# Two-layer hybrid backbone: attention, retention and a sixteen-expert feed-forward

A Trainium2 kernel in Tile, and a series of changes to it. Each change is traced through the code, then its result is given.

The kernel runs two layers, each a mixer (attention, retention, router) followed by `moe`, which loops over sixteen experts. Most of SBUF is handed out as 25 slots of 128x2048 by `Slots`; `Halves` cuts slots into two 1024-column halves, and while `hf.hold` is set freed halves are recycled without returning the slot. For each expert a gather brings 80 rows (64 latent, 16 context) into a half, `turned_x` turns and modulates them, `gate_up` runs eight weight steps, `turned_act` turns the activation into `aTs`, and `down` runs four more before a gated scatter-add into `acc` (the last expert's rows are added in `combine` instead). The work is skewed by one expert: `turned_act` and `down` for expert `e - 1` are written in the pass of expert `e`, while `Ahead` prefetches weights into free slots. Semaphores and slot waits are derived from the tile accesses in code order.

## The inputs

The reference program's inputs, by name, type and shape:

~~~text
x_prompt: float32 [1, 128, 1024]
x_sample: float32 [1, 512, 1024]
cache_attn_a_k: float32 [1, 2, 128, 2, 64]
cache_attn_a_v: float32 [1, 2, 128, 2, 64]
cache_attn_b_k: float32 [1, 2, 128, 4, 64]
cache_attn_b_v: float32 [1, 2, 128, 4, 64]
state_ret: float32 [1, 2, 2, 4, 64, 64]
c: float32 [1, 1024]
c_ctx: float32 [1024]
w_ada: float32 [2, 1024, 6144]
b_ada: float32 [2, 6144]
w_in: float32 [2, 1024, 2560]
w_out: float32 [2, 1024, 1024]
attn_sink: float32 [2, 8]
na_rpb: float32 [2, 4, 15, 31]
ret_decay: float32 [2, 2, 4]
ret_gn: float32 [2, 256]
ln1_g: float32 [2, 1024]
ln1_b: float32 [2, 1024]
ln2_g: float32 [2, 1024]
ln2_b: float32 [2, 1024]
w_router: float32 [2, 1024, 16]
w_gate_up: float32 [2, 16, 1024, 2048]
w_down: float32 [2, 16, 1024, 1024]
~~~

## The kernel

This version passes the check below. Parts that the changes do not touch are left out, as marked.

~~~python
import math
from contextlib import ExitStack
import numpy as np
import concourse.bass as bass
import concourse.tile as tile
from concourse import mybir
from concourse.bass import IndirectOffsetOnAxis
from concourse._compat import with_exitstack
F32 = mybir.dt.float32
F32R = mybir.dt.float32r
I32 = mybir.dt.int32
U32 = mybir.dt.uint32
AF = mybir.ActivationFunctionType
ALU = mybir.AluOpType
AX = mybir.AxisListType
DEPTH = 2
DM = 1024
NLAT = 512
NCTX = 128
NTOK = NLAT + NCTX
NT = NTOK // 128
HD = 64
NE = 16
CAPL = 64
CAPC = 16
CAP = CAPL + CAPC
ALPHA = (2 * DEPTH) ** 0.25
EPS = 1e-6
NEG = -1e30
GRID_W = 64
ROWS = 8
C_ID, C_SEL, C_N, C_REV, C_OFF, C_END = 0, 128, 136, 138, 266, 267
T_COS, T_SIN, T_M1, T_M2 = 0, 512, 1024, 1536
E_SUM = 9
KL = 9
KF = 4
NX = 2
GC = 1
ZL = 5
PO = 4
PT_ = 4
ZA = 1
AV = 2
EM = 1
EA = 4
LF = 2
SL = 2
SP_ = 4
MA = "00110011"
KS = 0
KE = [4, 4, 4, 5, 5, 5, 6, 6, 6]
RA = 2
RB = 1
RC = 1
RD = 2
WB = 1
OR1 = ["C0", "C1", "L0", "H0", "C2", "L1", "H1", "S0", "C3", "L2", "H2", "T0", "S1", "C4", "L3", "H3", "T1", "S2", "L4", "H4", "T2", "T3", "S3", "T4", "S4"]
OR2 = ["C0", "C1", "L0", "C2", "L1", "C3", "L2", "C4", "L3", "L4"]
RS = 0
XG = 0
PG = 0
YK = 2
RX = 2
PA = "ap"
PQ = "ap"
ST = 1
YO = 3
YS = 1
PR = "ro"
PGS = "gs"
NR = 1
WG = 1
WO = "0101"
PZ = "orz"
PY = "oz"
PI = 2
NQ = 2
YT = [8, 8, 8, 8, 3]
W1 = 1
ZS = 0
BG = [1, 1, 1, 1, 1, 1, 1, 1, 1, 2, 1, 2, 1, 2, 1, 1, 1, 1, 1, 1, 1, 1, 1, 1, 1, 1, 1, 1, 1, 1, 1, 1, 1, 1, 1, 1, 1, 1, 1, 1, 1, 1, 1, 1, 1, 1, 1, 1]
RZ = 0
WF = 1
NG = 0
SPN = 1
RE = 1
WN = 4
NI = 1
IP = 1
IN = "12355"
IW = 1
SQ = "S"
IE = "GG"
AA = 1
QG = 0
XF = 2
WK = 0
MF = "VAVAVVVV"
MC = "VVVVGGGG"
CN = 1
WS = 0
GA = 2
CP = 0
NB = 0
P2 = "ABACA"
CA = 0
TD = 1
PB = "ABABA"
SG = "0"
HG = "10000"
N_SLOTS = 25
KO = 1
MP = 2
TA = 5
TX = (1, 0)
AH_P = 1
KP = 2
KQ = 5
TX_ = 2
TK = 256
WP = 2
GP = 4
class Slots:
    def __init__(self, pool, n):
        self.pool, self.free_, self.n = pool, list(range(n)), 0
        self.of = {}
    def get(self, dt=F32, what="t"):
        i = self.free_.pop(0)
        self.n += 1
        t = self.pool.tile([128, 2048], dt, tag=f"s{i}", name=f"{what}_{self.n}")
        self.of[id(t)] = (i, t)
        return t
    def again(self, t, dt, what):
        self.free_.insert(0, self.of.pop(id(t))[0])
        return self.get(dt, what)
    def free(self, *ts):
        for t in ts:
            self.free_.append(self.of.pop(id(t))[0])
class Halves:
    def __init__(self, sl):
        self.sl, self.spare, self.of, self.hold = sl, {}, {}, False
    def get(self, dt=F32, what="h"):
        if self.spare.get(dt):
            t, i = self.spare[dt].pop(0)
        else:
            t, i = self.sl.get(dt, what), 0
            self.spare.setdefault(dt, []).append((t, 1))
        v = t[:, 1024 * i:1024 * i + 1024]
        self.of[id(v)] = (v, t, i, dt)
        return v
    def free(self, *vs):
        for v in vs:
            _, t, i, dt = self.of.pop(id(v))
            other = [x for x in self.spare.get(dt, []) if x[0] is t]
            if other and not self.hold:
                self.spare[dt].remove(other[0])
                self.sl.free(t)
            else:
                self.spare.setdefault(dt, []).append((t, i))
    def release(self):
        self.hold = False
        for dt, v in self.spare.items():
            for t, _ in [x for x in v if x[1] == 0]:
                if (t, 1) in [(y[0], y[1]) for y in v if y[0] is t]:
                    v[:] = [x for x in v if x[0] is not t]
                    self.sl.free(t)
class Ahead:
    def __init__(self, sl, ld):
        self.sl, self.ld, self.todo, self.have, self.spare, self.n, self.first = sl, ld, [], [], None, 0, None
    def add(self, aps):
        self.todo += aps
    def load(self):
        t = self.sl.get(F32, "w")
        if self.n > 0:
            self.n -= 1
            self.first(t, self.todo.pop(0))
        else:
            self.ld(t, self.todo.pop(0))
        self.have.append(t)
    def fill(self, n, keep):
        while self.todo and len(self.have) < n and len(self.sl.free_) > keep:
            self.load()
    def next(self):
        if not self.have:
            self.load()
        return self.have.pop(0)
def drain(g):
    while True:
        try:
            next(g)
        except StopIteration as r:
            return r.value
def run_all(order, **gens):
    while gens:
        for g in order:
            if g in gens:
                try:
                    next(gens[g])
                except StopIteration:
                    del gens[g]
                else:
                    yield
@with_exitstack
def hybrid_backbone_kernel(ctx: ExitStack, tc: tile.TileContext, a: dict):
    nc = tc.nc
    PS = bass.MemoryType.PSUM
    fx = ctx.enter_context(tc.tile_pool(name="fx", bufs=1))
    sm = ctx.enter_context(tc.tile_pool(name="sm", bufs=2))
    slp = ctx.enter_context(tc.tile_pool(name="slp", bufs=1))
    ps = ctx.enter_context(tc.tile_pool(name="ps", bufs=2, space=PS))
    dr = ctx.enter_context(tc.tile_pool(name="dr", bufs=1, space=bass.MemoryType.DRAM))
    sl = Slots(slp, N_SLOTS)
    hf = Halves(sl)
    def psA():
        return ps.tile([128, 512], F32, tag="A", name="pA", bufs=4)
    def psB():
        return ps.tile([128, 512], F32, tag="B", name="pB", bufs=2)
    def psC():
        return ps.tile([128, 512], F32, tag="C", name="pC", bufs=2)
    pieces, wslots, m0, m1 = {}, [], [], []
    def open_work():
        wslots[:] = [sl.get(F32, "work") for _ in range(2)]
        v = [x[:, 512 * i:512 * i + 512] for x in wslots for i in range(4)]
        pieces.update({"w": v[0:4], "wr": v[4:6], "wt": v[6:8]})
    def less_work():
        sl.free(wslots.pop())
        v = pieces["w"]
        pieces.update({"w": v[0:2], "wt": v[2:4]})
    def close_work():
        sl.free(*wslots)
        pieces.clear()
    def work(tag="w"):
        p = pieces[tag].pop(0)
        pieces[tag].append(p)
        return p
    V, S, G, T = nc.vector, nc.scalar, nc.gpsimd, nc.tensor
    queue = [nc.sync]
    def ld(out, in_):
        return queue[0].dma_start(out, in_)
    st = nc.sync.dma_start
    def f32(x):
        return x.bitcast(F32)
    ahead = Ahead(sl, ld)
    def ahead_layer(l):
        ahead.add([a["win"][l, ci] for ci in (2, 0, 1, 3, 4, 5, 8, 7, 6, 9)])
        ahead.add([a["wout"][l, k // 2, k % 2] for k in range(4)])
        for e in range(NE + 1):
            if e < NE:
                ahead.add([a["wgu"][l, e, 128 * ko:128 * ko + 128] for ko in range(8)])
            if e > 0:
                ahead.add([a["wdn"][l, e - 1, k] for k in range(4)])
    ahead_layer(0)
    def weights(n, keep, parts=1, after=None, E=V, s_after=None):
# ... lines 254 to 257 left out
        else:
            hi = sl.get(F32R, "wh")
            ahead.fill(n, keep)
            raw = ahead.next()
            lo = sl.again(ahead.spare, F32R, "wl") if ahead.spare is not None else sl.get(F32R, "wl")
            ahead.spare = raw
        if s_after is not None:
            for i in range(parts):
                w = 2048 // parts
                s = slice(w * i, w * i + w)
                with tc.issue_after(s_after):
                    S.activation(hi[:, s], raw[:, s], AF.Copy)
                with tc.issue_after(after):
                    E.tensor_tensor(lo[:, s], raw[:, s], f32(hi[:, s]), op=ALU.subtract)
        elif after is not None:
            with tc.issue_after(after):
                split(hi, lo, raw, parts, E)
# ... lines 275 to 279 left out
    lo_op, hi_op = [], []
    def split(hi, lo, src, parts=1, E=V):
        w = src.shape[-1] // parts
        for i in range(parts):
            s = (Ellipsis, slice(w * i, w * i + w)) if parts > 1 else (Ellipsis,)
            hi_op[:] = [S.activation(hi[s], src[s], AF.Copy)]
            lo_op[:] = [E.tensor_tensor(lo[s], src[s], f32(hi[s]), op=ALU.subtract)]
    def mm3(out, lh, ll, rh, rl, first, last):
        T.matmul(out, lh, rh, start=first, stop=False)
        T.matmul(out, lh, rl, start=False, stop=False)
        T.matmul(out, ll, rh, start=False, stop=last)
    def mm3x2(pairs):
        for x, y, first, last in ((0, 0, True, False), (0, 1, False, False), (1, 0, False, True)):
            for out, lh, ll, rh, rl in pairs:
                T.matmul(out, (lh, ll)[x], (rh, rl)[y], start=first, stop=last)
    def copy(i, out, in_):
        if i % 2:
            V.tensor_copy(out, in_)
        else:
            S.activation(out, in_, AF.Copy)
    cst = fx.tile([128, C_END], F32, name="cst")
    ld(cst, a["cst"])
    ident = cst[:, C_ID:C_ID + 128]
    par = fx.tile([128, 40], F32, name="par")
    ld(par, a["par"])
    sink = par[:, 0:16].rearrange("p (l h) -> p l h", l=2)
    cT = fx.tile([128, 16], F32, name="cT")
    ld(cT, a["cT"])
    cE = fx.tile([128, 41], F32, name="cE")
    V.memset(cE, math.e)
    aff2 = [fx.tile([128, 32], F32, name=f"aff{i}") for i in range(2)]
    for i in range(2):
        V.memset(aff2[i], 0.0)
    selc = fx.tile([32, 2, 32], F32, name="selc")
    V.memset(selc, 0.0)
    half = fx.tile([128, 8], F32, name="half")
    V.memset(half, -0.5)
    def expo(out, x, n):
        return G.tensor_tensor(out, cE[:x.shape[0], :n], x, op=ALU.pow)
    pool_last, dve_last = [], []
    def rsqrt(out, var, n, name):
        v = sm.tile([128, n], F32, name=name, tag=name)
        dve_last[:] = [V.tensor_scalar(v, var, EPS, None, op0=ALU.add).ins]
        pool_last[:] = [G.tensor_tensor(out, v, half[:, :n], op=ALU.pow).ins]
# ... lines 324 to 330 left out
    mst = fx.tile([128, 8, 32], F32, name="mst")
    V.memset(mst, 0.0)
    V.tensor_mul(mst[:, :, 0:2], cT.rearrange("p (k c) -> p k c", c=2), mexp.rearrange("p (k c) -> p k c", c=2))
    mrow = [dr.tile([2, 12, 512], F32, name=f"mrow{l}") for l in range(DEPTH)]
    znd = [dr.tile([NTOK, DM], F32, name=f"znd{l}") for l in range(DEPTH)]
    acc = [dr.tile([NTOK, DM], F32, name=f"acc{l}") for l in range(DEPTH)]
    xres = dr.tile([NTOK, DM], F32, name="xres")
    decR = dr.tile([2, 20, 128], F32, name="decR")
    decT = dr.tile([2, 4, 256], F32, name="decT")
    dcy = {}
    def decays():
        lg = fx.tile([128, 24], F32, name="lg")
# ... lines 343 to 348 left out
        E = fx.tile([128, 2, 20], F32, name="E")
# ... lines 350 to 352 left out
        gp = fx.tile([128, 16], F32, name="gp")
# ... lines 354 to 356 left out
        expo(gp, gpa, 16)
        pt = psC()
        T.transpose(pt[:40, 0:128], E.rearrange("p l k -> p (l k)"), ident)
        ET = work()[0:40, 0:128]
        S.activation(ET, pt[:40, 0:128], AF.Copy)
        G.dma_start(decR.rearrange("l k n -> (l k) n"), ET)
        for l in range(2):
# ... lines 364 to 368 left out
    def decay_tables(l):
        DT = m0[0][:, 0:512].rearrange("p (h i) -> p h i", h=4)
        rev = work()
        src = bass.AP(tensor=decT.tensor, offset=decT.offset + l * 1024,
                      ap=[[1, 128], [256, 4], [1, 128]])
        ld(rev.rearrange("p (h i) -> p h i", h=4), src)
        pr = psB()
        T.matmul(pr, cst[:, C_REV:C_REV + 128], rev, start=True, stop=True)
        V.tensor_copy(DT.rearrange("p h i -> p (h i)"), pr)
        xi = m0[0][:, 512:1024].rearrange("p (a d i) -> p a d i", a=2, d=2)
        for h in range(2):
            for d in range(2):
                src = bass.AP(tensor=decR.tensor, offset=decR.offset + (l * 20 + (12 if d else 0) + h) * 128,
                              ap=[[0, 64], [256, 2], [1, 128]])
                ld(xi[64 * h:64 * h + 64, :, d, :], src)
        for aa in range(2):
            for d in range(2):
# ... lines 386 to 388 left out
    def turn_rows(mb, r):
        pt = psC()
        for cc in range(4):
            T.matmul(pt[:, 8 * cc:8 * cc + 8], mb[r, 128 * cc:128 * cc + 128], cst[r, C_SEL:C_SEL + 8],
                     start=True, stop=True)
        return pt[:, 0:32].rearrange("p (cc g c) -> p cc g c", cc=4, g=4)
    def ada_first(l):
        m = modT[l] = fx.tile([128, 4, 4, 2], F32, name="modT", tag="modT")
# ... lines 397 to 423 left out
    def ada(l, qs):
        for q in qs:
# ... lines 426 to 445 left out
            if q == 1:
                mod2[l] = fx.tile([128, 2, 2, 4, 2], F32, name="mod2", tag="mod2")
# ... lines 448 to 452 left out
    def sh1(l, ko, c):
        return modT[l][:, ko % 4, ko // 4, c:c + 1]
    def sc1(l, ko, c):
        return modT[l][:, ko % 4, 2 + ko // 4, c:c + 1]
    def mrow_b(l, c, j, out):
        n, m = out.shape
        ld(out, bass.AP(tensor=mrow[l].tensor, offset=mrow[l].offset + (c * 12 + j) * 512,
                        ap=[[0, n], [1, m]]))
    def in_row_b(ap, out):
        n = out.shape[0]
        ld(out, bass.AP(tensor=ap.tensor, offset=ap.offset, ap=[[0, n], [1, ap.shape[-1]]]))
    class HT:
        pass
    def alloc_hT():
        h = HT()
        h.hi = [sl.get(F32R, "hhi") for _ in range(2)]
        h.lo = [sl.get(F32R, "hlo") for _ in range(2)]
        h.cx = sl.get(F32R, "hcx")
        return h
    def modulate(e, x, scale, shift):
        if e == "A":
            S.activation(x, x, AF.Identity, scale=scale, bias=shift)
        else:
            (G if e == "G" else V).tensor_scalar(x, x, scale, shift, op0=ALU.mult, op1=ALU.add)
# ... lines 477 to 506 left out
    def ln_stats(z):
        bs = sm.tile([128, 2, 6], F32, name="bs", tag="bs")
# ... lines 509 to 514 left out
        mv = sm.tile([128, 2], F32, name="mv", tag="mv")
        V.bn_aggr(mv, bs.rearrange("p a b -> p (a b)"))
        rs = sm.tile([128, 1], F32, name="rs1", tag="rs1")
        rsqrt(rs, mv[:, 1:2], 1, "rsv1")
        nm = sm.tile([128, 1], F32, name="nmr", tag="nmr")
        (G if NG else V).tensor_scalar(nm, mv[:, 0:1], rs, -1.0, op0=ALU.mult, op1=ALU.mult)
        return rs, nm
    def hT_tile(h, t, xn, GB):
        c = 1 if t == 4 else 0
        for kk in range(2):
            E = G if HG[t] in ("3", str(kk + 1)) else V
# ... lines 526 to 546 left out
    def hl(h, ko):
        kk, j = divmod(ko, 4)
        return h.hi[kk][:, 512 * j:512 * j + 512], h.lo[kk][:, 512 * j:512 * j + 512]
    def hc(h, ko):
        return h.cx[:, 128 * ko:128 * ko + 128], h.cx[:, 1024 + 128 * ko:1024 + 128 * ko + 128]
    def wchunk(l, ci):
        return weights(AH_P, KP, WP)
    def lat_cols_(h, w, s):
        p = psA()
        for ko in range(8):
            o = 256 * ko + 128 * s
            hi, lo = hl(h, ko)
            mm3(p, w[0][:, o:o + 128], w[1][:, o:o + 128], hi, lo, ko == 0, ko == 7)
            if ko % YK == YK - 1:
                yield
        return p
# ... lines 563 to 572 left out
    def ctx_toks_(h, w, p=None):
        p = p or psA()
        for ko in range(8):
            o = 256 * ko
            hi, lo = hc(h, ko)
            mm3(p[:, 0:256], hi, lo, w[0][:, o:o + 256], w[1][:, o:o + 256], ko == 0, ko == 7)
            if ko % (2 * YK) == 2 * YK - 1:
                yield
        return p
    def ctx_T(tok, n):
        p = psC()
        for j in range(n):
            T.transpose(p[:, 128 * j:128 * j + 128], tok[:, 128 * j:128 * j + 128], ident)
        return p[:, 0:128 * n]
    A_POS = [[0, 1, 3], [0, 1, 2, 3], [1, 2, 3, 4], [2, 3, 4]]
    shuf = [(i + 16) % 32 for i in range(32)]
    def rope(t0, tab):
        t1 = work()
        V.stream_shuffle(out=t1, in_=t0, mask=shuf)
        G.tensor_tensor(t0, t0, tab[:, T_COS:T_COS + 512], op=ALU.mult)
        V.tensor_mul(t1, t1, tab[:, T_SIN:T_SIN + 512])
        V.tensor_add(t0, t0, t1)
    def first_w(l):
        return weights(AH_P, KP, SP_, E=G if l and SG == '1' else V)
# ... lines 597 to 632 left out
    def mixer(l, h, A, bg):
        n_steps = [0]
        def step():
            for _ in range(BG[n_steps[0]] if l == 0 else 1):
                next(bg, None)
            n_steps[0] += 1
        def lat_cols(w, s):
            return lat_cols_(h, w, s)
        def ctx_toks(w):
            return ctx_toks_(h, w)
        cs4 = sl.get(F32R, "cs")
        catA = sl.get(F32, "catA")
        def rows(j):
            return slice(64 * (j % 2), 64 * (j % 2) + 64)
        def soft_prep(mx, n, sk):
            if sk is not None:
                V.tensor_max(mx, mx, sk)
            nm = sm.tile([128, n], F32, name="nm", tag="nm", bufs=4)
            V.tensor_scalar(nm, mx, -1.0, None, op0=ALU.mult)
            es = None
            if sk is not None:
                es = sm.tile([128, n], F32, name="es", tag="es", bufs=4)
# ... lines 655 to 657 left out
        def soft_den(den, es):
            if es is not None:
                V.tensor_add(den, den, es)
            V.reciprocal(den, den)
        def ctx_attn(qh, ql, kh, kl, nh, sk, s):
# ... lines 663 to 665 left out
            mx = sm.tile([128, nh], F32, name="mx", tag="mx", bufs=4)
            V.tensor_reduce(mx, p[:, 0:128 * nh].rearrange("p (j k) -> p j k", j=nh), axis=AX.X, op=ALU.max)
            nm, es = soft_prep(mx, nh, sk)
            den = sm.tile([128, nh], F32, name="den", tag="den", bufs=4)
# ... lines 670 to 679 left out
        def turn_probs(s, W, PT):
            for i in range(2):
                o = (s.shape[-1] // 2) * i
                pt = psC()
                for b in range(W // 128):
                    T.transpose(pt[:, 128 * b:128 * b + 128], s[:, o + 128 * b:o + 128 * b + 128], ident)
                copy(i, PT[:, W * i:W * i + W], pt[:, 0:W])
        def normed(po, nh, den):
            V.reciprocal(den, den)
            tok = work("wt")
            V.tensor_tensor(tok[:, 0:64 * nh].rearrange("p (j d) -> p j d", j=nh),
                            po[:, 0:64 * nh].rearrange("p (j d) -> p j d", j=nh),
                            den[:, :, None].to_broadcast([128, nh, 64]), op=ALU.mult)
            return ctx_T(tok, nh // 2)
# ... lines 694 to 715 left out
        def ctxA():
# ... lines 717 to 719 left out
            for kv in range(2):
# ... lines 721 to 725 left out
                PT = wa[:, 1024 + 512 * kv:1536 + 512 * kv]
# ... lines 727 to 735 left out
        def attnA():
# ... lines 737 to 741 left out
            def scores(qb, j):
                pos = A_POS[qb]
                W = 128 * len(pos)
                mask = (tab[:, M1 + 128:M1 + 512], tab[:, M1:M1 + 512], tab[:, M2:M2 + 512], tab[:, M2:M2 + 384])[qb]
                if j == 0:
                    qbs[qb] = (psA(), sm.tile([128, 8], F32, name="denA", tag="denA"))
                den = qbs[qb][1]
                s = hf.get(F32, "sA")
                mx = sm.tile([128, 2], F32, name="mx", tag="mx2", bufs=4)
# ... lines 751 to 772 left out
            def values(qb, j, s):
                pos = A_POS[qb]
                n = len(pos)
                W = 128 * n
                po, den = qbs[qb]
                PT = hf.get(F32, "PTA")
# ... lines 779 to 795 left out
        def staged(units, scores, values):
            prev = None
            for u in units:
                s = scores(*u)
                yield
                if prev is not None:
                    yield from values(*prev)
                prev = (*u, s)
            yield from values(*prev)
        B = {}
# ... lines 806 to 868 left out
        def attnB():
            qB, kB, vB = B["qB"], B["kB"], B["vB"]
            vv = vB[:, 0:1280].rearrange("p (b d) -> p b d", b=5)
            KB = [(0, 1), (1, 2), (2, 3), (0, 3)]
            ns = {}
            def scores(n, aa):
                if aa == 0:
                    ns[n] = (psA(), sm.tile([128, 4], F32, name="denB", tag="denB"))
# ... lines 877 to 880 left out
                mx = sm.tile([128, 2], F32, name="mx", tag="mx2", bufs=4)
# ... lines 882 to 903 left out
            def values(n, aa, s):
                kb = (KB[n][0], KB[n][1], 4)
                po, den = ns[n]
                PT = hf.get(F32, "PTB")
# ... lines 908 to 946 left out
        C = {}
# ... lines 948 to 1000 left out
        def states():
# ... lines 1002 to 1015 left out
            for t in (0, 3, 1, 2, 4):
                if t < 4:
# ... lines 1018 to 1021 left out
                    kt = work()
                    S.activation(kt[:, 0:256], pt[:, 0:256], AF.Copy)
                else:
                    kt = cxC[:, 512:768]
# ... lines 1026 to 1028 left out
                for d in range(2):
                    z = E[:, l, 8:12] if d == 0 else E[:, l, 4:8]
                    V.tensor_tensor(vzv[:, :, d, :], v4, z[:, :, None].to_broadcast([128, 4, 64]), op=ALU.mult)
                pk = psA()
                for aa in range(2):
# ... lines 1034 to 1054 left out
        def retention(t, cs):
            qC, vcx, gC, Sv, DT, xi = (C[k] for k in ("qk", "vcx", "g", "Sv", "DT", "xi"))
            kC, vC, cxC = qC[:, 1024:2048], vcx[:, 0:1280], vcx[:, 1280:2048]
            def qk(j, x):
                r, aa = rows(j), j // 2
                if t < 4:
                    return (qC if x == 0 else kC)[r, 512 * aa + 128 * t:512 * aa + 128 * t + 128]
                return cxC[r, 256 * x + 128 * aa:256 * x + 128 * aa + 128]
            AT = work("wr")
# ... lines 1064 to 1073 left out
            if t < 4:
                o = 1024 + 512 * (t % 2)
                qx = m0[0][:, o:o + 512]
                V.tensor_tensor(qx.rearrange("p (a d i) -> p a d i", a=2, d=2),
                                qC[:, 0:1024].rearrange("p (a i) -> p a i", a=2)[:, :, None, 128 * t:128 * t + 128]
                                .to_broadcast([128, 2, 2, 128]), xi, op=ALU.mult)
            yield
            po = psA()
            for aa in range(2):
# ... lines 1083 to 1087 left out
                for hh in range(2):
                    o = 128 * aa + 64 * hh
                    T.matmul(po[:, o:o + 64], ATv[:, aa, hh, :], vC[:, 256 * t + o:256 * t + o + 64],
                             start=(t == 4), stop=(t == 4 or hh == 1))
            p4 = po[:, 0:256].rearrange("p (h e) -> p h e", h=4)
            mu = sm.tile([128, 4], F32, name="mu", tag="mu")
# ... lines 1094 to 1097 left out
            s4 = dd[:, 256:512].rearrange("p (h e) -> p h e", h=4)
            V.tensor_tensor(d4, p4, mu[:, :, None].to_broadcast([128, 4, 64]), op=ALU.subtract)
            S.activation(dd[:, 256:512], dd[:, 0:256], AF.Square)
            var = sm.tile([128, 4], F32, name="var", tag="var")
            V.tensor_reduce(var, s4, axis=AX.X, op=ALU.add)
            V.tensor_scalar(var, var, 1.0 / HD, None, op0=ALU.mult)
            rs = sm.tile([128, 4], F32, name="rs", tag="rs")
            rsqrt(rs, var, 4, "rsv")
            V.tensor_tensor(d4, d4, rs[:, :, None].to_broadcast([128, 4, 64]), op=ALU.mult)
            V.tensor_mul(dd[:, 0:256], dd[:, 0:256], gC[:, 256 * t:256 * t + 256])
            yield
            split(cs[:, 768:1024], cs[:, 1792:2048], ctx_T(dd, 2))
        def prep():
            W = G if WG else V
# ... lines 1112 to 1114 left out
            lnT = fx.tile([128, 2, 8], F32, name="lnT", tag="lnT")
            ld(lnT, a["ln1T"][l].rearrange("p (x k) -> p x k", x=2))
            GB1 = fx.tile([128, 2, 2, 8], F32, name="GB1", tag="GB1")
            m2 = mod2[l].rearrange("p x g cc c -> p x c (g cc)")
            W.tensor_tensor(GB1, m2[:, 1:2].to_broadcast([128, 2, 2, 8]),
                            lnT[:, :, None, :].to_broadcast([128, 2, 2, 8]), op=ALU.mult)
            W.tensor_tensor(GB1[:, 1], GB1[:, 1], m2[:, 0], op=ALU.add)
            wrG = m1[0][:, 0:512].rearrange("p (x c k e) -> p x c k e", x=2, c=2, k=8)
            for x in range(2):
                for c in range(2):
                    W.tensor_tensor(wrG[:, x, c], wr, GB1[:, x, c][:, :, None].to_broadcast([128, 8, 16]),
                                    op=ALU.mult)
            ones = m1[0][:, 1792:1920]
# ... lines 1128 to 1132 left out
            V.tensor_reduce(wsum.rearrange("p x c e -> p (x c) e"),
                            pw.rearrange("p (y k e) -> p y e k", y=4, k=8), axis=AX.X, op=ALU.add)
            R.update(GB1=GB1, wrG=wrG, wsum=wsum)
            yield
        R = {}
        def projection():
            yield from projC()
            yield from run_all(PGS, g=projG(), s=states())
            for _ in bg:
                yield
            yield from prep()
            for t in range(NR):
                css[t] = sl.get(F32R, "cs")
                yield from retention(t, css[t])
# ... lines 1147 to 1151 left out
        def gates(n):
            g = hf.get(F32, "g1")
            for c in range(2):
                mrow_b(l, c, 4 + n, g[:, 512 * c:512 * c + 512])
            return g
        g1 = [gates(0)]
        m1_, GB1, wrG, wsum = m1[0], R["GB1"], R["wrG"], R["wsum"]
        lgs = m1[0][:, 1920:2000]
        affT = m1_[0:32, 512:896]
# ... lines 1161 to 1163 left out
        TT = m1[0][0:64, 1536:1600].rearrange("p (x n) -> p x n", x=2)
        RR = m1[0][0:64, 1600:1664].rearrange("p (x n) -> p x n", x=2)
        def topk(w, other, k, vals, ids, off):
            n = w.shape[0]
            ix = fx.tile([32, CAPL], U32, name="ix", tag="ix")[0:n]
# ... lines 1169 to 1177 left out
        def out_mm(t, w, p, kos):
            cs = css[t]
            for ko in kos:
                wh, wl = w[ko // 4]
                o = 512 * (ko % 4)
                mm3(p, cs[:, 128 * ko:128 * ko + 128], cs[:, 1024 + 128 * ko:1152 + 128 * ko],
                    wh[:, o:o + 512], wl[:, o:o + 512], ko == 0, ko == 7)
# ... lines 1185 to 1201 left out
        pe_last, act_last = [], []
        def z_T(t, kk):
            p = psC()
            z = zs[t]
            for j in range(4):
                mm = T.transpose(p[:, 128 * j:128 * j + 128], z[:, 512 * kk + 128 * j:512 * kk + 128 * j + 128], ident)
            if PI > 1:
                pe_last[:] = [mm.ins]
            hT = work()
            S.activation(hT, p, AF.Copy)
            yield
            pl = psB()
            for j in range(4):
                mm = T.matmul(pl[:, 0:16], hT[:, 128 * j:128 * j + 128], wrG[:, 0, t // 4, 4 * kk + j, :],
                              start=(j == 0), stop=(j == 3))
            pe_last[:] = [mm.ins]
            return pl[:, 0:16]
        def first_logits(t):
            p = yield from z_T(t, 0)
            V.tensor_copy(lgs[:, 16 * t:16 * t + 16], p)
        stats = {}
        def row_stats(t):
            mv = sm.tile([128, 2], F32, name="mv", tag="mvo", bufs=4)
            V.bn_aggr(mv, bss[t].rearrange("p a b -> p (a b)"))
            rs = sm.tile([128, 1], F32, name="rs1", tag="rs1o", bufs=4)
            rsqrt(rs, mv[:, 1:2], 1, "rsv1o")
            nmu = sm.tile([128, 2], F32, name="nmu", tag="nmu", bufs=4)
            V.tensor_scalar(nmu[:, 0:1], mv[:, 0:1], -1.0, None, op0=ALU.mult)
            V.tensor_mul(nmu[:, 1:2], nmu[:, 0:1], rs)
            stats[t] = rs, nmu
        def router(t):
# ... lines 1233 to 1240 left out
            mx = sm.tile([128, 1], F32, name="rmx", tag="rmx", bufs=4)
            V.tensor_reduce(mx, lg, axis=AX.X, op=ALU.max)
            ex = sm.tile([128, 16], F32, name="ex", tag="ex", bufs=4)
            if RE:
                V.tensor_scalar(mx, mx, -1.0, None, op0=ALU.mult)
                den = sm.tile([128, 1], F32, name="rden", tag="rden", bufs=4)
                S.activation(ex, lg, AF.Exp, bias=mx, accum_out=den)
                V.reciprocal(mx, den)
            else:
                lt = sm.tile([128, 16], F32, name="lt", tag="lt", bufs=4)
# ... lines 1251 to 1264 left out
        def init(stage, after):
            for t in [t for t in to_init if int(IN[t]) <= stage]:
                to_init.remove(t)
                z = zs[t]
                with tc.issue_after(after):
                    G.tensor_tensor(z, z, agb[0][:, 0:1024], op=ALU.mult)
                G.tensor_tensor(z, z, agb[0][:, 1024:2048], op=ALU.add)
                st(acc[l][128 * t:128 * t + 128], z)
                hf.free(z)
                if t == NT - 1:
                    sl.free(*agb)
        to_init = []
        agb = []
        def start_rows():
            agb.append(sl.get(F32, "lngb"))
            in_row_b(a["ln1g"][l:l + 1], agb[0][:, 0:1024])
            in_row_b(a["ln1b"][l:l + 1], agb[0][:, 1024:2048])
            S.activation(agb[0], agb[0], AF.Copy, scale=ALPHA)
        wo = [weights(AH_P, KP, E=G if WO[i] == "1" else V) for i in range(2)]
        for t in range(NT):
            ret = iter(())
            for u in range(t + 2):
                if u == NT or u < NR or u in started:
                    continue
                started.add(u)
# ... lines 1290 to 1308 left out
            if t < 4:
                split(cs[:, 0:512], cs[:, 1024:1536], catA[:, 512 * t:512 * t + 512])
                src = catB.rearrange("p (j n) -> p j n", j=2)[:, :, 128 * t:128 * t + 128]
                split(cs[:, 512:768].rearrange("p (j n) -> p j n", j=2),
                      cs[:, 1536:1792].rearrange("p (j n) -> p j n", j=2), src)
            if t == 3:
                sl.free(catA)
# ... lines 1316 to 1327 left out
        for t in range(NT):
# ... lines 1329 to 1334 left out
            ahead.fill(99, KO)
        topk(affT[:, 0:256], affT2, CAPL, cand[:, 0], cand[:, 1], cst[0:32, C_OFF:C_OFF + 1])
        drain(router(NT - 1))
        init(5, pool_last[0])
        topk(affT[0:16, 256:384], affT2[0:16, 0:128], CAPC, selc[0:16, 0, 0:CAPC], selc[0:16, 1, 0:CAPC], float(NLAT))
        V.tensor_copy(canR, cand[:, :, ::-1])
        gsel = fx.tile([96, 2, 32], F32, name="gsel", tag="gsel")
# ... lines 1342 to 1354 left out
        idx = fx.tile([CAP, 16], I32, name="idx", tag="idx")
# ... lines 1356 to 1359 left out
        hf.free(g1[1])
        for w in wo:
            sl.free(*w)
        return gsel, idx, (last.ins, act_last[0]), GB1, init
    def moe(l, gsel, idx, crit, GB1, init):
        gateL = fx.tile([128, 16], F32, name="gateL", tag="gateL")
        gateC = fx.tile([64, 32], F32, name="gateC", tag="gateC")
        for n in range(2):
            V.tensor_copy(gateL[64 * n:64 * n + 64], gsel[0:64, 0, 0:16])
            V.tensor_copy(gateC[32 * n:32 * n + 32], gsel[64:96, 0, :])
        g2 = hf.get(F32, "g2")
        for n in range(2):
            mrow_b(l, 0, 10 + n, g2[64 * n:64 * n + 64, 0:512])
            mrow_b(l, 1, 10 + n, g2[32 * n:32 * n + 32, 512:1024])
        def gather(e):
            xg = hf.get(F32, "xg")
            r = G.indirect_dma_start(out=xg[0:CAP, 0:1024], out_offset=None, in_=znd[l],
                                     in_offset=IndirectOffsetOnAxis(ap=idx[:, e:e + 1], axis=0))
            g_last[:] = [r.ins]
            return xg
        g_last = []
        def ld_after(out, in_):
            with tc.issue_after(g_last[0]):
                G.dma_start(out, in_)
        xTs = sl.get(F32, "xT")
        aTs = hf.get(F32, "aT")
        bufs = [xTs[:, 0:768], xTs[:, 1024:1792]]
        for x in bufs + [aTs]:
            G.memset(x[:, 512:768], 0.0)
        def turned_x(src, first=False):
            dst = bufs.pop(0)
            bufs.append(dst)
            dl = dst[:, 0:512].rearrange("p (k n) -> p k n", k=8)
            dc = dst[:, 512:768].rearrange("p (k n) -> p k n", k=8)
            for kk in range(2):
                p = psC()
                for j in range(4):
                    ko = 4 * kk + j
                    T.transpose(p[:, CAP * j:CAP * j + CAP], src[0:CAP, 128 * ko:128 * ko + 128], ident[0:CAP, 0:CAP])
                pv = p[:, 0:4 * CAP].rearrange("p (j n) -> p j n", j=4)
                for c, d, n0, n in ((0, dl, 0, CAPL), (1, dc, CAPL, CAPC)):
                    dk = d[:, 4 * kk:4 * kk + 4, 0:n]
                    if not first or kk == 0:
                        for i, op in ((0, ALU.mult), (1, ALU.add)):
                            V.tensor_tensor(dk, dk if i else pv[:, :, n0:n0 + n],
                                            GB1[:, i, c, 4 * kk:4 * kk + 4][:, :, None].to_broadcast([128, 4, n]), op=op)
                    else:
                        for j in range(4):
                            S.activation(dk[:, j], pv[:, j, n0:n0 + n], AF.Identity,
                                         scale=GB1[:, 0, c, 4 * kk + j:4 * kk + j + 1],
                                         bias=GB1[:, 1, c, 4 * kk + j:4 * kk + j + 1])
            hf.free(src)
            return dst
        def turned_act(act):
            p = psC()
            for j in range(4):
                T.transpose(p[:, 128 * j:128 * j + 128], act[:, 128 * j:128 * j + 128], ident)
            S.activation(aTs[:, 0:512].rearrange("p (n j t) -> p j n t", n=2, j=4),
                         p.rearrange("p (j n t) -> p j n t", j=4, n=2), AF.Copy)
            p = psC()
            for j in range(4):
                T.transpose(p[:, 128 * j:128 * j + 128], act[:, 512 + 128 * j:640 + 128 * j], ident)
            pv = p.rearrange("p (j g n t) -> p j g n t", j=4, g=2, n=2)
            gT = aTs[:, 768:896].rearrange("p (j n t) -> p j n t", j=4, n=2)
            cv = aTs[:, 512:768].rearrange("p (n j t) -> p j n t", n=2, j=4)
            for n in range(2):
                S.activation(gT[:, :, n], pv[:, :, 0, n, 0:CAPC], AF.Silu)
                V.tensor_tensor(cv[:, :, n, 0:CAPC], gT[:, :, n], pv[:, :, 1, n, 0:CAPC], op=ALU.mult)
            hf.free(act)
            return aTs
        def lat(p, x, w, ko):
            for n in range(2):
                for i in range(2):
                    g = 2 * n + i
                    T.matmul(p[32 * g:32 * g + 32], x[:, 64 * ko + 32 * i:64 * ko + 32 * i + 32],
                             w[:, 512 * n:512 * n + 512], start=(ko == 0), stop=(ko == 7))
        def cxt(p, g, x, w, ko, first, last):
            T.matmul(p[32 * g:32 * g + 32], x[:, 512 + 32 * ko:544 + 32 * ko], w, start=first, stop=last)
        def gate_up(e, xT, prev, xg):
            nxt = None
            pl, pc = [psA(), psA()], psA()
            for ko in range(8):
                if ko == TX_ and xg is not None:
                    nxt = turned_x(xg)
                if ko == TA and prev is not None:
                    prev = turned_act(prev)
                ahead.fill(99, keep(e))
                w = ahead.next()
                for q in range(2):
                    lat(pl[q], xT, w[:, 1024 * q:1024 * q + 1024], ko)
                for n in range(4):
                    cxt(pc, n, xT, w[:, 512 * n:512 * n + 512], ko, ko == 0, ko == 7)
                sl.free(w)
            act = hf.get(F32, "act")
            S.activation(act[:, 0:512], pl[0], AF.Silu)
            V.tensor_mul(act[:, 0:512], act[:, 0:512], pl[1])
            S.activation(act[:, 512:1024], pc, AF.Copy)
            return act, prev, nxt
        def down(e, aT):
            last = e == NE - 1
            y = hf.get(F32, "y")
            yy = (hf.get(F32R, "yh"), hf.get(F32R, "yl")) if last else None
            pl, pc = psB(), psB()
            for k in range(4):
                ahead.fill(99, keep(e))
                w = ahead.next()
                for i in range(2):
                    lat(pl, aT, w[:, 1024 * i:1024 * i + 1024], 2 * k + i)
                for i in range(2):
                    for n in range(2):
                        cxt(pc, 2 * i + n, aT, w[:, 1024 * i + 512 * n:1024 * i + 512 * n + 512], 2 * k + i, k == 0, k == 3)
                sl.free(w)
            for n in range(2):
                r = slice(64 * n, 64 * n + 64)
                V.scalar_tensor_tensor(y[0:CAPL, 512 * n:512 * n + 512], pl[r], gateL[r, e:e + 1], g2[r, 0:512],
                                       op0=ALU.mult, op1=ALU.mult)
            tC = hf.get(F32, "yC")
            S.activation(tC[0:64, 0:512], pc[64:128], AF.Copy)
            V.tensor_tensor(tC[0:64, 512:1024], pc[0:64], tC[0:64, 0:512], op=ALU.add)
            for n in range(2):
                r = slice(32 * n, 32 * n + CAPC)
                V.scalar_tensor_tensor(y[CAPL:CAP, 512 * n:512 * n + 512], tC[r, 512:1024], gateC[r, e:e + 1],
                                       g2[r, 512:1024], op0=ALU.mult, op1=ALU.mult)
            hf.free(tC)
            if last:
                split(yy[0][0:CAP], yy[1][0:CAP], y[0:CAP])
                sl.free(xTs)
                hf.free(y, aTs)
                return yy
            G.indirect_dma_start(out=acc[l], out_offset=IndirectOffsetOnAxis(ap=idx[:, e:e + 1], axis=0),
                                 in_=y[0:CAP, 0:1024], in_offset=None, compute_op=ALU.add)
            hf.free(y)
        def keep(e):
            return KL if e >= 14 else KQ
        accs, hot = [], []
        def one_hot():
            io = hf.get(F32, "iota")
            ld(io[0:CAP, 0:NTOK],
               bass.AP(tensor=a["iota"].tensor, offset=a["iota"].offset, ap=[[0, CAP], [1, NTOK]]))
            hot.append(hf.get(F32R, "onehot"))
            V.tensor_scalar(hot[0][0:CAP, 0:NTOK], io[0:CAP, 0:NTOK], gsel[0:CAP, 1, NE - 1:NE], None,
                            op0=ALU.is_equal)
            hf.free(io)
        hf.hold = True
        xgs = [gather(e) for e in range(GA)]
        init(6, g_last[0])
        ahead.n, ahead.first = NQ, ld_after
        xT, prev = turned_x(xgs[0], True), None
        for e in range(NE):
            if e == E_SUM:
                one_hot()
            if e + GA < NE:
                xgs.append(gather(e + GA))
            act, aT, xT = gate_up(e, xT, prev, xgs[e + 1] if e + 1 < NE else None)
            init(7, g_last[0])
            if prev is not None:
                down(e - 1, aT)
            prev = act
        hf.release()
        if AA == 1:
            accs.extend([hf.get(F32, "acc") for _ in range(NT)])
        open_work()
        if AA == 2:
            accs.extend([hf.get(F32, "acc") for _ in range(NT)])
        ahead.fill(KF, 4)
        yh, yl = down(NE - 1, turned_act(prev))
        for t in range(NT):
            if AA == 0:
                accs.append(hf.get(F32, "acc"))
            sums = (G if SQ == "G" else nc.sync).dma_start(accs[t], acc[l][128 * t:128 * t + 128])
        hf.free(g2)
        oh = hot[0]
        if l + 1 < DEPTH:
            if LF:
# ... lines 1534 to 1537 left out
        def combine(t):
            ps_ = []
            for n in range(2):
                s = slice(512 * n, 512 * n + 512)
                p = {"A": psA, "B": psB, "C": psC}[(PB if l + 1 < DEPTH else P2)[t]]()
                if c_last and t >= CP and (n == 0 or CN):
                    with tc.issue_after(c_last[-2 if CP == 2 and len(c_last) > 1 else -1]):
                        T.matmul(p, ident, accs[t][:, s], start=True, stop=False)
                else:
                    T.matmul(p, ident, accs[t][:, s], start=True, stop=False)
                T.matmul(p, oh[0:CAP, 128 * t:128 * t + 128], yh[0:CAP, s], start=False, stop=False)
                mm = T.matmul(p, oh[0:CAP, 128 * t:128 * t + 128], yl[0:CAP, s], start=False, stop=True)
                if CN or n:
                    c_last.append(mm.ins)
                ps_.append(p)
# ... lines 1553 to 1555 left out
        return combine, sums.ins
    first = {}
    def ln2(l, combine, sums):
        h = GB = A = None
        if l + 1 < DEPTH:
            w = first_w(l + 1) if WB == 1 else first.get(l + 1)
            queue[0] = G if SQ == "G" or QG else nc.sync
            with tc.issue_after(sums):
                A, tile_A = start_A(l + 1, w)
            queue[0] = nc.sync
            h = alloc_hT()
        gb = None
        if h is None or not RZ:
            gb = sl.get(F32, "ln2")
            queue[0] = G if SQ == "G" or QG else nc.sync
            with tc.issue_after(sums):
                in_row_b(a["ln2g"][l:l + 1], gb[:, 0:1024])
                in_row_b(a["ln2b"][l:l + 1], gb[:, 1024:2048])
            queue[0] = nc.sync
        if h is not None:
            lnT = fx.tile([128, 2, 8], F32, name="lnT", tag="lnT")
            ld(lnT, a["lnT"][l].rearrange("p (x k) -> p x k", x=2))
            GB = fx.tile([128, 2, 8, 2], F32, name="GBT", tag="GBT")
# ... lines 1579 to 1596 left out
        def turn_tile(t):
            hT_tile(h, t, xs[t][1], GB)
# ... lines 1599 to 1613 left out
        for f, t in [(o[0], int(o[1])) for o in (OR2 if h is None else OR1)]:
# ... lines 1615 to 1622 left out
            else:
                tile_A(h, t)
        if gb is not None:
            sl.free(gb)
        return h, A
# ... lines 1628 to 1632 left out
    def bg0():
        yield from ada(0, [1, 2])
        yield from ada(1, [0])
    def bg1():
        yield from ada(1, [1, 2])
# ... lines 1638 to 1684 left out
def _layout(i):
    f = {k: np.asarray(v) for k, v in i.items()}
    L = DEPTH
# ... lines 1688 to 1707 left out
    m["win"] = w.reshape(L, 8, 128, 10, 256).transpose(0, 3, 2, 1, 4).reshape(L, 10, 128, 2048)
    rows = cols[:512] + list(range(512, 1024))
    w = f["w_out"][:, rows, :]
    m["wout"] = w.reshape(L, 2, 4, 128, 2, 512).transpose(0, 4, 1, 3, 2, 5).reshape(L, 2, 2, 128, 2048)
    m["wgu"] = f["w_gate_up"]
# ... lines 1713 to 1742 left out
_OUTS = {
# ... lines 1744 to 1748 left out
def kernel(**inputs):
# ... lines 1750 to 1754 left out
    for k, v in arrays.items():
        a[k] = nc.dram_tensor(k, v.shape, mybir.dt.from_np(v.dtype), kind="ExternalInput").ap()
    for k, s in _OUTS.items():
        a[k] = nc.dram_tensor(k, s, F32, kind="ExternalOutput").ap()
# ... lines 1759 to 1771 left out
~~~

## The check

Each version is built for the chip and then run in the instruction-level simulator with its race detector on. The run must end, and the outputs must be finite and agree with the reference within bounds. A version can fail by a data race (a PSUM bank conflict among them), a semaphore race, a deadlock, NaN or inf, wrong values, a read of memory that it has not written, or a refusal by the build. The simulator fills memory that was never written with NaN and refuses most reads of bytes that still belong to an earlier tile. Tile gives a tile its slot at its first write; tiles of one tag take their slots in the order in which the code first writes them, while other ready work may be reordered; a deadlock over slots is found when the kernel is built.

## Change 1, to the kernel above

~~~diff
--- before.py
+++ after.py
@@ -111,7 +111,7 @@
 N_SLOTS = 25
 KO = 1
 MP = 2
-TA = 5
+TA = 0
 TX = (1, 0)
 AH_P = 1
 KP = 2
@@ -1372,7 +1372,7 @@
             mrow_b(l, 0, 10 + n, g2[64 * n:64 * n + 64, 0:512])
             mrow_b(l, 1, 10 + n, g2[32 * n:32 * n + 32, 512:1024])
         def gather(e):
-            xg = hf.get(F32, "xg")
+            xg = xgb[e % 3]
             r = G.indirect_dma_start(out=xg[0:CAP, 0:1024], out_offset=None, in_=znd[l],
                                      in_offset=IndirectOffsetOnAxis(ap=idx[:, e:e + 1], axis=0))
             g_last[:] = [r.ins]
@@ -1384,13 +1384,28 @@
         xTs = sl.get(F32, "xT")
         aTs = hf.get(F32, "aT")
         bufs = [xTs[:, 0:768], xTs[:, 1024:1792]]
-        for x in bufs + [aTs]:
+        for x in bufs:
             G.memset(x[:, 512:768], 0.0)
+        def squares(out, rows, q):
+            V.transpose(out, rows.rearrange("p (k q f) -> p k q f", q=4, f=32)[:, :, q, :])
         def turned_x(src, first=False):
             dst = bufs.pop(0)
             bufs.append(dst)
             dl = dst[:, 0:512].rearrange("p (k n) -> p k n", k=8)
             dc = dst[:, 512:768].rearrange("p (k n) -> p k n", k=8)
+            if not first:
+                turn = hf.get(F32, "turn")
+                tl = turn[:, 0:512].rearrange("p (k n) -> p k n", k=8)
+                t_c = turn[:, 512:768].rearrange("p (k n) -> p k n", k=8)
+                for g, out in ((0, tl[:, :, 0:32]), (1, tl[:, :, 32:64]), (2, t_c)):
+                    for q in range(4):
+                        squares(out[32 * q:32 * q + 32], src[32 * g:32 * g + 32, 0:1024], q)
+                for c, d, tr, n in ((0, dl, tl, CAPL), (1, dc, t_c, CAPC)):
+                    for i, op in ((0, ALU.mult), (1, ALU.add)):
+                        V.tensor_tensor(d[:, :, 0:n], d[:, :, 0:n] if i else tr[:, :, 0:n],
+                                        GB1[:, i, c, :][:, :, None].to_broadcast([128, 8, n]), op=op)
+                hf.free(turn)
+                return dst
             for kk in range(2):
                 p = psC()
                 for j in range(4):
@@ -1399,7 +1414,7 @@
                 pv = p[:, 0:4 * CAP].rearrange("p (j n) -> p j n", j=4)
                 for c, d, n0, n in ((0, dl, 0, CAPL), (1, dc, CAPL, CAPC)):
                     dk = d[:, 4 * kk:4 * kk + 4, 0:n]
-                    if not first or kk == 0:
+                    if kk == 0:
                         for i, op in ((0, ALU.mult), (1, ALU.add)):
                             V.tensor_tensor(dk, dk if i else pv[:, :, n0:n0 + n],
                                             GB1[:, i, c, 4 * kk:4 * kk + 4][:, :, None].to_broadcast([128, 4, n]), op=op)
@@ -1408,23 +1423,18 @@
                             S.activation(dk[:, j], pv[:, j, n0:n0 + n], AF.Identity,
                                          scale=GB1[:, 0, c, 4 * kk + j:4 * kk + j + 1],
                                          bias=GB1[:, 1, c, 4 * kk + j:4 * kk + j + 1])
-            hf.free(src)
+            V.memset(xgb[0][64:96], 0.0)
             return dst
         def turned_act(act):
-            p = psC()
-            for j in range(4):
-                T.transpose(p[:, 128 * j:128 * j + 128], act[:, 128 * j:128 * j + 128], ident)
-            S.activation(aTs[:, 0:512].rearrange("p (n j t) -> p j n t", n=2, j=4),
-                         p.rearrange("p (j n t) -> p j n t", j=4, n=2), AF.Copy)
-            p = psC()
-            for j in range(4):
-                T.transpose(p[:, 128 * j:128 * j + 128], act[:, 512 + 128 * j:640 + 128 * j], ident)
-            pv = p.rearrange("p (j g n t) -> p j g n t", j=4, g=2, n=2)
-            gT = aTs[:, 768:896].rearrange("p (j n t) -> p j n t", j=4, n=2)
-            cv = aTs[:, 512:768].rearrange("p (n j t) -> p j n t", n=2, j=4)
+            for g in range(4):
+                n, i = divmod(g, 2)
+                dv = aTs[:, 256 * n:256 * n + 256].rearrange("p (j t) -> p j t", j=4)[:, :, 32 * i:32 * i + 32]
+                for q in range(4):
+                    squares(dv[32 * q:32 * q + 32], act[32 * g:32 * g + 32, 0:512], q)
             for n in range(2):
-                S.activation(gT[:, :, n], pv[:, :, 0, n, 0:CAPC], AF.Silu)
-                V.tensor_tensor(cv[:, :, n, 0:CAPC], gT[:, :, n], pv[:, :, 1, n, 0:CAPC], op=ALU.mult)
+                dv = aTs[:, 512 + 128 * n:640 + 128 * n].rearrange("p (j t) -> p j t", j=4)
+                for q in range(4):
+                    squares(dv[32 * q:32 * q + 32], act[32 * n:32 * n + 32, 512:1024], q)
             hf.free(act)
             return aTs
         def lat(p, x, w, ko):
@@ -1453,7 +1463,11 @@
             act = hf.get(F32, "act")
             S.activation(act[:, 0:512], pl[0], AF.Silu)
             V.tensor_mul(act[:, 0:512], act[:, 0:512], pl[1])
-            S.activation(act[:, 512:1024], pc, AF.Copy)
+            S.activation(act[0:64, 512:1024], pc[0:64], AF.Silu)
+            up = hf.get(F32, "up")
+            S.activation(up[0:64, 0:512], pc[64:128], AF.Copy)
+            V.tensor_mul(act[0:64, 512:1024], act[0:64, 512:1024], up[0:64, 0:512])
+            hf.free(up)
             return act, prev, nxt
         def down(e, aT):
             last = e == NE - 1
@@ -1501,7 +1515,11 @@
                             op0=ALU.is_equal)
             hf.free(io)
         hf.hold = True
-        xgs = [gather(e) for e in range(GA)]
+        xgb = [hf.get(F32, "xg") for _ in range(3)]
+        xgs = [gather(0)]
+        for x in xgb[1:]:
+            V.memset(x[64:96], 0.0)
+        xgs += [gather(e) for e in range(1, GA)]
         init(6, g_last[0])
         ahead.n, ahead.first = NQ, ld_after
         xT, prev = turned_x(xgs[0], True), None
@@ -1515,6 +1533,7 @@
             if prev is not None:
                 down(e - 1, aT)
             prev = act
+        hf.free(*xgb)
         hf.release()
         if AA == 1:
             accs.extend([hf.get(F32, "acc") for _ in range(NT)])
~~~

The change turns gathered rows after the first, and all activations, with 32x32 `V.transpose` blocks, gates the context part before turning it, keeps three fixed `xgb` buffers and sets `TA` to 0. Two things are to be checked: whether every byte that `squares` reads, rows 80 to 95 of `xgb` included, has been written, and whether its blocks land in the `aTs` and `dst` layout that `lat` and `cxt` read.

`gather` writes rows 0 to 79, and `squares` with `g` = 2 reads rows 64 to 95. `V.memset(x[64:96], 0.0)` stands before `gather(1)` and `gather(2)`, which overwrite rows 64 to 79 and leave zeros in 80 to 95. `xgb[0]` is first read as `src[0:CAP]` and zeroed after that; its next fill, `gather(3)`, comes in pass `e` = 1. No gather touches the zeros. In `act`, columns 0 to 511 are written on 128 rows, columns 512 to 1023 on rows 0 to 63, the only ones read there.

The Trainium skill, "VectorE: DVE Perf Modes", gives independent 32x32 blocks. Row `32g+t`, feature `128k+32q+f` goes to partition `32q+f`, column `64k+32g+t` of `tl`, the order `lat` reads. In `aTs` the column is `256n+64j+32i+t`, which is `64ko+32i+t` for `ko = 4n+j`; context lands at `512+32ko+t`. All 32 values of `t` and four of `q` fill columns 0 to 767, so `aTs` needs no memset. `dst` keeps its zero padding, since only `0:n` is written. With `TA` = 0, `turned_act` still follows `down(e - 2)`, the last reader of `aTs`, in code.

Verdict: it passes the check.

Result: the version passed the check.

## Change 2, on top of change 1

This one passes the check and is taken as given; some later changes start from it.

~~~diff
--- before.py
+++ after.py
@@ -111,7 +111,7 @@
 N_SLOTS = 25
 KO = 1
 MP = 2
-TA = 0
+TA = 5
 TX = (1, 0)
 AH_P = 1
 KP = 2
@@ -1533,7 +1533,6 @@
             if prev is not None:
                 down(e - 1, aT)
             prev = act
-        hf.free(*xgb)
         hf.release()
         if AA == 1:
             accs.extend([hf.get(F32, "acc") for _ in range(NT)])
~~~

## Change 3, on top of change 2

~~~diff
--- before.py
+++ after.py
@@ -1372,7 +1372,7 @@
             mrow_b(l, 0, 10 + n, g2[64 * n:64 * n + 64, 0:512])
             mrow_b(l, 1, 10 + n, g2[32 * n:32 * n + 32, 512:1024])
         def gather(e):
-            xg = xgb[e % 3]
+            xg = hf.get(F32, "xg")
             r = G.indirect_dma_start(out=xg[0:CAP, 0:1024], out_offset=None, in_=znd[l],
                                      in_offset=IndirectOffsetOnAxis(ap=idx[:, e:e + 1], axis=0))
             g_last[:] = [r.ins]
@@ -1400,6 +1400,7 @@
                 for g, out in ((0, tl[:, :, 0:32]), (1, tl[:, :, 32:64]), (2, t_c)):
                     for q in range(4):
                         squares(out[32 * q:32 * q + 32], src[32 * g:32 * g + 32, 0:1024], q)
+                hf.free(src)
                 for c, d, tr, n in ((0, dl, tl, CAPL), (1, dc, t_c, CAPC)):
                     for i, op in ((0, ALU.mult), (1, ALU.add)):
                         V.tensor_tensor(d[:, :, 0:n], d[:, :, 0:n] if i else tr[:, :, 0:n],
@@ -1423,7 +1424,7 @@
                             S.activation(dk[:, j], pv[:, j, n0:n0 + n], AF.Identity,
                                          scale=GB1[:, 0, c, 4 * kk + j:4 * kk + j + 1],
                                          bias=GB1[:, 1, c, 4 * kk + j:4 * kk + j + 1])
-            V.memset(xgb[0][64:96], 0.0)
+            hf.free(src)
             return dst
         def turned_act(act):
             for g in range(4):
~~~

The change has `gather` take a fresh `xg` half per expert, which `turned_x` frees after its reads, and removes the memset of `xgb[0]`; the three `xgb` halves stay allocated. Two things are to be checked: whether rows 80 to 95 of each `xg` that `squares` reads have been written, and whether `sl` can supply the fresh halves while `xgb` is held.

`gather` writes `xg[0:CAP, 0:1024]`, 80 rows, and `squares` with `g` = 2 reads `src[64:96]`. In the version it starts from, memsets put zeros in rows 80 to 95 of the three fixed buffers. Those left in place, over `xgb[1:]`, now fill halves that no gather and no read uses.

The halves go out in order: `g2` and `aTs` share one tile, `xgb[0]` and `xgb[1]` the next, `xgb[2]` and `gather(0)` a third, and `gather(1)` opens a fourth. The starting version also holds four once `up` is taken; here `turn` in pass 1 is the ninth live half and opens a fifth, and `keep(e)` is `KQ = 5`, which stops prefetch at five free slots, so supply does not decide. `turned_x(xgs[0], True)` reads `src[0:CAP]` only. In `gate_up(0)`, at `ko == TX_`, `turned_x(xgs[1])` reaches `squares` on rows 64 to 95 of the freshly opened `xg` tile. Sixteen of those rows were never written in it and still belong to the slot's earlier tile, so the read is refused. A chip would lose nothing: they land in columns 16 to 31 of `t_c`, and `tr[:, :, 0:n]` stops at 16.

Verdict: it reads memory that it has not written, or goes out of bounds.

Result: the version read memory that it had not written, or went out of bounds.

~~~text
RuntimeError: Attempt to read data for sbuf tensor xg_144_3740 (id: 313) accessed memory that's potentially conflicting with
  - work_2_86 (line 130, id: 15)
~~~

## Change 4, on top of change 1

~~~diff
--- before.py
+++ after.py
@@ -1463,11 +1463,7 @@
             act = hf.get(F32, "act")
             S.activation(act[:, 0:512], pl[0], AF.Silu)
             V.tensor_mul(act[:, 0:512], act[:, 0:512], pl[1])
-            S.activation(act[0:64, 512:1024], pc[0:64], AF.Silu)
-            up = hf.get(F32, "up")
-            S.activation(up[0:64, 0:512], pc[64:128], AF.Copy)
-            V.tensor_mul(act[0:64, 512:1024], act[0:64, 512:1024], up[0:64, 0:512])
-            hf.free(up)
+            S.activation(act[:, 512:1024], pc, AF.Copy)
             return act, prev, nxt
         def down(e, aT):
             last = e == NE - 1
~~~

The change makes `gate_up` copy all of `pc` into `act[:, 512:1024]` in place of the SiLU and the product with `up`. Two things are to be checked: whether the SiLU and the product of gate and up are still applied to the context part before `down` reads `aTs`, and whether the rows of `act` that `squares` reads are all written.

In the version it starts from, `gate_up` forms the gated context product in rows 0 to 63, and `turned_act` has no arithmetic left: it calls `squares`, pure 32x32 transposes, on `act[32 * n:32 * n + 32, 512:1024]` for `n` = 0 and 1. `cxt` fills `pc` with four 32-row groups from columns `512 * n` of the weights, so rows 0 to 63 are gate and rows 64 to 127 are up. `S.activation(act[:, 512:1024], pc, AF.Copy)` now carries both over unchanged.

Columns 512 to 767 of `aTs` therefore receive the raw gate. No line applies `AF.Silu` to it, and the up rows are read by nobody. `down` multiplies `g` by the down weights where `silu(g) * u` belongs, and the result goes through `tC` into `y[CAPL:CAP]` and on to the context rows.

Every row that `squares` reads is written, since the copy covers all 128, so no read is refused. The latent columns 0 to 511 keep their SiLU and product. The context rows come out finite and wrong for every expert.

Verdict: it gives wrong values.

Result: the version gave wrong values.

~~~text
output 0 (1, 128, 1024): relative error 8.350e-02 (under 2e-2 is asked for); farthest at (0, 127, 18): 3.8334929943084717 for 5.1451311111450195
output 1 (1, 512, 1024): relative error 2.552e-05 (under 2e-2 is asked for); farthest at (0, 31, 164): 0.36294025182724 for 0.3612101674079895
output 2 (1, 2, 128, 2, 64): relative error 3.094e-02 (under 2e-2 is asked for); farthest at (0, 1, 127, 0, 40): 0.0839293971657753 for 0.41343748569488525
output 3 (1, 2, 128, 2, 64): relative error 3.077e-02 (under 2e-2 is asked for); farthest at (0, 1, 127, 1, 58): -0.35774287581443787 for -0.7420297861099243
output 4 (1, 2, 128, 4, 64): relative error 3.066e-02 (under 2e-2 is asked for); farthest at (0, 1, 127, 1, 0): 0.2910865247249603 for 0.6867531538009644
[cut]
~~~

## Change 5, on top of change 2

~~~diff
--- before.py
+++ after.py
@@ -1533,6 +1533,7 @@
             if prev is not None:
                 down(e - 1, aT)
             prev = act
+        hf.free(*xgb)
         hf.release()
         if AA == 1:
             accs.extend([hf.get(F32, "acc") for _ in range(NT)])
~~~

The change frees the three `xgb` halves after the expert loop, just before `hf.release`. Two things are to be checked: whether every gather into `xgb` and every read of it by `turned_x` precedes that free in the code, and whether the slots that `hf.release` then returns can be taken by `accs` and `open_work` without a cycle of waits.

The last `gather` call is for expert 15, in pass `e` = 13, because of `if e + GA < NE`. The last `turned_x` on an `xgb` half is for `xgs[15]`, in pass 14; pass 15 hands `gate_up` a `None`. The memset of `xgb[0]` belongs to the first `turned_x`, before the loop. After the loop, `down(NE - 1, turned_act(prev))` touches `act`, `aTs`, `g2`, the gates, weights and halves taken after the free, so the free follows every use.

Under `hf.hold` the F32 halves peak inside `down` at eight: `g2`, `aTs`, three `xgb`, `act`, `y`, `yC`. That is four tiles. After the loop `g2`, `aTs` and the last `act` are live, so `hf.release` returns two whole tiles and leaves one spare half. The five `accs` take that half and two slots. `open_work` takes two more, and from expert 14 on `keep(e)` is `KL = 9`, which stops prefetch at nine free slots. Each returned tile has its last access before the free in code, while `accs` and the work pieces are first written later. Every wait points backwards, so no circle can form.

Verdict: it passes the check.

Result: the version passed the check.

## Change 6, on top of change 2

~~~diff
--- before.py
+++ after.py
@@ -1414,7 +1414,7 @@
                 pv = p[:, 0:4 * CAP].rearrange("p (j n) -> p j n", j=4)
                 for c, d, n0, n in ((0, dl, 0, CAPL), (1, dc, CAPL, CAPC)):
                     dk = d[:, 4 * kk:4 * kk + 4, 0:n]
-                    if kk == 0:
+                    if not first or kk == 0:
                         for i, op in ((0, ALU.mult), (1, ALU.add)):
                             V.tensor_tensor(dk, dk if i else pv[:, :, n0:n0 + n],
                                             GB1[:, i, c, 4 * kk:4 * kk + 4][:, :, None].to_broadcast([128, 4, n]), op=op)
@@ -1533,6 +1533,7 @@
             if prev is not None:
                 down(e - 1, aT)
             prev = act
+        hf.free(*xgb)
         hf.release()
         if AA == 1:
             accs.extend([hf.get(F32, "acc") for _ in range(NT)])
~~~

The change widens the condition for the vector path after the TensorE transposes to `not first or kk == 0` and frees the `xgb` halves after the expert loop. Two things are to be checked: whether that condition selects the right path for every `first` and `kk` that reach it, and whether no use of `xgb` follows the free.

`turned_x` has an `if not first:` block that ends in `return dst`, ahead of `for kk in range(2)`. Only the call `turned_x(xgs[0], True)` reaches the loop. There `not first` is false, so `not first or kk == 0` has the value of `kk == 0`: `kk` = 0 takes the two `V.tensor_tensor` steps, `kk` = 1 the four `S.activation` calls per part. Both form `pv` times `GB1[:, 0, c]` plus `GB1[:, 1, c]`, on `ko` 0 to 3 and 4 to 7, so all eight blocks of `dst` are filled, by the same instructions as in the version it starts from.

`xgb` is used by `gather`, by the memsets before the loop, by the transposes in that first call, and by `squares`. The final gather stands in pass 13, the final `squares` on gathered rows in pass 14, and `hf.free(*xgb)` after pass 15. What follows reads `act`, `aTs`, `g2`, `hot` and `accs`. The free runs while `hf.hold` is set, so the halves go to `spare`, and `hf.release` returns only tiles with both halves spare. The tile of the live `act` stays taken.

Verdict: it passes the check.

Result: the version passed the check.
